# A change to a kernel

A Trainium2 kernel in raw Bass. Each change is traced through the code before it is run; then its result is given, and at the end why.

## The inputs

From the reference program:

~~~python
D_MODEL = 1024
BATCH = 1
SEQ = 256
DEPTH = 2
CHUNK = 64
MEM_LEN = 256
Q_BLOCK = 128
N_MIXERS = 2
DA_HEADS = 6
DA_HEAD_DIM = 64
DA_WIDTH = DA_HEADS * 2 * DA_HEAD_DIM
HG_HEADS = 6
HG_KEY_DIM = 128
HG_VAL_DIM = 128
HG_KEY_WIDTH = HG_HEADS * HG_KEY_DIM
HG_VAL_WIDTH = HG_HEADS * HG_VAL_DIM
MEM_HEADS = 4
MEM_HEAD_DIM = 64
MEM_WIDTH = MEM_HEADS * MEM_HEAD_DIM
MIX_WIDTH = DA_WIDTH + MEM_WIDTH
D_FF_DENSE = 2816
N_EXPERTS = 8
TOP_K = 2
D_FF_EXPERT = 3584
EPS = 1e-6
MASK_VALUE = -1e30
N_A = (DEPTH + 1) // 2
N_B = DEPTH // 2
F32 = jnp.float32
DEPTH_2 = 1
D_MIX = D_MODEL
GLA_HEADS = 4
GLA_DV = (D_MIX // 2) // GLA_HEADS
GLA_DK = GLA_DV // 2
GLA_GATE_RANK = 16
GLA_TAU = 16.0
GLA_CHUNK = 64
MOBA_HEADS = 8
MOBA_HD = (D_MIX - GLA_HEADS * GLA_DV) // MOBA_HEADS
MOBA_BLOCK = 256
MOBA_TOPK = 3
MOBA_QCHUNK = 8
REL_BUCKETS = 32
REL_MAX_DIST = 128
D_FF = 4 * D_MODEL
N_ADA = 6
GLA_QK_W = GLA_HEADS * GLA_DK
GLA_V_W = GLA_HEADS * GLA_DV
D_IN = sum(IN_WIDTHS)
def setup_inputs(seed=0):
    out = dict(first_inputs(seed))
    for name, value in second_inputs(seed + 1).items():
        if name != "x":
            out[name + "_2"] = value
    return out
def setup_inputs(seed=0):
    import zlib
    import numpy as np
    out = dict(_drawn_inputs(seed))
    spreads = {}
    factors = {'a_lam_k1': 3.059,
     'a_lam_q2': 3.217,
     'a_subln': 6.119,
     'a_mem_norm': 8.0,
     'b_norm_mix': 4.196,
     'b_out_norm': 8.0,
     'b_mem_norm': 8.0,
     'dense_norm': 4.298,
     'b_gla_gate_2': 3.188,
     'g_gla_out_2': 3.45,
     'moe_norm': 8.0}
    for name, (base, spread) in spreads.items():
        noise = np.random.default_rng([zlib.crc32(name.encode()), seed]).standard_normal(out[name].shape)
        drawn = base * np.exp(spread * noise) if base else spread * noise
        out[name] = __import__('jax').numpy.asarray(drawn.astype(out[name].dtype))
    for name, factor in factors.items():
        out[name] = (out[name] * factor).astype(out[name].dtype)
    return out
~~~

## The kernel

This version passes the check below. Parts that the changes do not touch are left out, as marked.

~~~python
from contextlib import ExitStack
import numpy as np
import concourse.bass as bass
from concourse import mybir
F32 = mybir.dt.float32
F32R = mybir.dt.float32r
BF16 = mybir.dt.bfloat16
I32 = mybir.dt.int32
U32 = mybir.dt.uint32
ALU = mybir.AluOpType
ACT = mybir.ActivationFunctionType
AX = mybir.AxisListType
P = 128
SEQ = 256
TILES = SEQ // P
D = 1024
KC = D // P
# ... lines 18 to 24 left out
HG_HEADS = 6
# ... lines 26 to 34 left out
GLA_TAU = 16.0
MOBA_PAIRS = 4
BUCKETS = 32
# ... lines 38 to 43 stand in the diff
SPLIT = 2
HID = 256
DENSE_STEPS = FF_DENSE // HID
EXPERT_STEPS = FF_EXPERT // HID
FF2_STEPS = FF2 // HID
# ... lines 49 to 53 left out
C_ALL = C_BEFORE + EXPERTS * EXPERTS
# ... lines 55 to 83 left out
class Signals:
    def __init__(self, who, semaphore, numbers):
        self.who, self.semaphore, self.numbers = who, semaphore, numbers
        self.name, self.sem, self.n = None, None, 0
    def stage(self, name):
        self.name = f"{self.who}_{name}"
        self.sem, self.n = self.semaphore(self.name), 0
# ... lines 91 to 98 left out
    def last(self):
        return self.sem, self.n
def program(nc, A, consts, buckets, out, semaphores, numbers, known, stages, capacity):
    ctx = ExitStack()
    def sb(name, shape, dt=F32, stack=ctx):
        return stack.enter_context(nc.sbuf_tensor(name, shape, dt))
    def semaphore(name):
        if name not in semaphores:
            semaphores[name] = ctx.enter_context(nc.semaphore(name))
        return semaphores[name]
    def at(*label):
        if known is None:
            return semaphore("prep_dry"), 1
        name, n = known[label]
        return semaphore(name), n
    with ctx:
        raw = sb("raw", [P, RING, UNIT])
        w_hi = sb("w_hi", [P, SPLIT, UNIT], F32R)
        w_lo = sb("w_lo", [P, SPLIT, UNIT], F32R)
        x = sb("x", [P, TILES, D])
        gain = sb("gain", [P, 2, D])
        hT_hi = sb("hT_hi", [P, KC, SEQ], F32R)
        hT_lo = sb("hT_lo", [P, KC, SEQ], F32R)
        con = sb("con", [P, C_ALL])
# ... lines 123 to 128 stand in the diff
        sums = sb("sums", [P, 2, 4])
        headsq = sb("headsq", [P, TILES * HG_HEADS])
        neg_lam = sb("neg_lam", [P, 4])
        lb = sb("lb", [P, 4, HG_HEADS])
        b_gate = sb("b_gate", [P, 2])
        flag = sb("flag", [P, 2], I32)
        ident = con[:, C_IDENT:C_IDENT + P]
        over = ExitStack()
        proj = sb("proj", [P, TILES, 3584], F32, over)
        work = sb("work", [P, 9728], F32, over)
# ... lines 139 to 152 left out
        w_router = sb("w_router", [P, KC, EXPERTS], F32, over)
# ... lines 154 to 158 left out
        chosen = sb("chosen", [P, TILES, EXPERTS], F32, over)
        share = sb("share", [P, TILES, EXPERTS], F32, over)
        share2 = sb("share2", [P, TILES, EXPERTS], F32, over)
# ... lines 162 to 173 stand in the diff
        hid2_hi = sb("hid2_hi", [P, 3, 2, SEQ], F32R, over)
        hid2_lo = sb("hid2_lo", [P, 3, 2, SEQ], F32R, over)
# ... lines 176 to 193 stand in the diff
            def __init__(self, name, first=0, credit=0):
                self.first, self.credit = first, credit
                self.landed = [semaphore(f"{name}landed{i}") for i in range(RING)]
                self.hi = semaphore(f"{name}hi_ready")
                self.lo = semaphore(f"{name}lo_ready")
                self.hi_used = semaphore(f"{name}unit_hi_used")
                self.used = semaphore(f"{name}unit_used")
        ring = Ring("")
        more_ring = Ring("more_", G["experts"], RING)
# ... lines 203 to 210 stand in the diff
        block = ctx.enter_context(nc.Block())
        def wide(ap):
# ... lines 213 to 219 stand in the diff
        W_down = A["moe_w_down"].rearrange("l e (k p) n -> p (l e) k n", p=P)
        W_ff1 = wide(A["w_ff1_2"])
        W_ff2 = wide(A["w_ff2_2"])
        def columns(n):
            return [(c, min(512, n - c)) for c in range(0, n, 512)]
        COLS = {"kv_a": columns(512), "kv_b": columns(512), "a_in": columns(3 * DA_W + 256),
                "a_out": columns(D), "b_in": columns(4 * HG_W + 256), "b_out": columns(D),
                "in_2": [(0, 512), (512, 512), (1024, 512), (1552, 512), (2064, 512), (2576, 512)],
                "out_2": columns(D)}
        def repeat(eng, n, body):
            with eng.Fori(0, n) as i:
                body(i)
# ... lines 232 to 237 left out
        def part(buf, start, *dims):
            n = int(np.prod(dims))
            names = "abc"[:len(dims)]
            pattern = "p (" + " ".join(names) + ") -> p " + " ".join(names)
            return buf[:, start:start + n].rearrange(pattern, **dict(zip(names, dims)))
# ... lines 243 to 273 left out
        class Decayed:
# ... lines 275 to 289 left out
            def rows(self, h):
# ... lines 291 to 306 left out
        class Loop:
            def __init__(self, name):
                self.gated = semaphore(f"{name}_gated")
                self.hidden = semaphore(f"{name}_hidden")
                self.turned = semaphore(f"{name}_hidden_turned")
                self.hid_hi = semaphore(f"{name}_hidden_hi")
                self.hid_lo = semaphore(f"{name}_hidden_lo")
        class ExpertLoop(Loop):
            def __init__(self, name):
                super().__init__(name)
                self.picked = semaphore(f"{name}_picked")
                self.pick_turned = semaphore(f"{name}_pick_turned")
                self.staged = semaphore(f"{name}_pick_staged")
                self.pickT = semaphore(f"{name}_pickT")
                self.gathered = semaphore(f"{name}_gathered")
                self.slots_hi = semaphore(f"{name}_slots_hi")
                self.slots_lo = semaphore(f"{name}_slots_lo")
                self.y_hi = semaphore(f"{name}_y_hi")
                self.y_lo = semaphore(f"{name}_y_lo")
                self.scattered = semaphore(f"{name}_scattered")
                self.added = semaphore(f"{name}_added")
        dense_loop = Loop("dense")
# ... lines 329 to 334 stand in the diff
                pool.wait_ge(*at(tag, "before", level if level > 1 else 0))
                if level > 0:
# ... lines 337 to 341 left out
                pool.tensor_tensor(o, a, b, ALU.mult).then_inc(S(tag, "keys", level), 1)
        assert EXPERT_STEPS % 2 == 0 and EXPERT_STEPS * 3 % RING == 0
# ... lines 344 to 359 left out
        def _(sp):
            def load(R, g, rounds, src, split):
                before = g - R.first - RING + 1 + R.credit
                if before > 0:
                    sp.wait_ge(R.hi, before + RING * rounds)
                    sp.wait_ge(R.lo, before + RING * rounds)
                dst = split(raw[:, g % RING, :])
                for n in range(2):
                    if split is two:
                        d, c = dst[:, :, n, :], src[:, :, n, :]
                    else:
                        k = dst.shape[1] // 2
                        d, c = dst[:, n * k:(n + 1) * k, :], src[:, n * k:(n + 1) * k, :]
                    sp.dma_start(d, c).then_inc(R.landed[g % RING], 16)
            def half(n):
                return lambda u: u[:, 0:4 * n].rearrange("p (k n) -> p k n", k=4)
# ... lines 376 to 405 left out
            if have("experts"):
                def experts(R):
# ... lines 408 to 420 left out
                    def first():
# ... lines 422 to 435 left out
                    expert_order(sp, first,
                                 lambda e, i: one_round(NEXT_ROUND, PER_EXPERT * e + i, e, i + 1), tail,
                                 lambda e: one_round(NEXT_FIRST, PER_EXPERT * e, e + 1, 0))
                experts(ring)
# ... lines 440 to 457 stand in the diff
                load(ring, G["in_2"] + 12, 0, W["in_2"][:, :, 1536:1552],
                     lambda u: u[:, 0:KC * GLA_RANK].rearrange("p (k n) -> p k n", k=KC))
            if have("out_2"):
                for j in range(2):
                    load_block("out_2", j)
            if have("ff_2"):
                def ff_up(g, rounds, step):
                    load(ring, g, rounds, W_ff1[:, :, bass.ds(step * HID, HID)],
                         lambda u: u.rearrange("p (k n) -> p k n", k=KC))
# ... lines 467 to 476 left out
                repeat(sp, FF2_STEPS // 3, ff_steps)
                ff_up(G["ff_2"] + 30, 0, 15)
                ff_down(G["ff_2"] + 31, 0, 15)
        @block.gpsimd
        def _(pool):
            S = Signals("pool", semaphore, numbers)
# ... lines 483 to 488 stand in the diff
                n = uses[0]
                name = GAINS[n]
                src = A[name]
                if len(src.shape) == 2:
                    src = src[0]
                if n >= 2:
                    pool.wait_ge(*at("gain used", n - 2))
                pool.dma_start(gain[:, n % 2, 0:src.shape[0]], src.partition_broadcast(P)).then_inc(gain_in[n % 2], 16)
# ... lines 497 to 502 left out
            pool.dma_start(relx[0:BUCKETS, :], A["rel_bias_2"]).then_inc(loaded["rel"], 16)
            pool.dma_start(onehot, buckets).then_inc(loaded["rel"], 16)
            pool.dma_start(x[:, :, :], A["x"][0].rearrange("(t p) d -> p t d", p=P)).then_inc(loaded["x"], 16)
            lam4 = lam_place()
            for n, name in enumerate(("a_lam_q1", "a_lam_q2", "a_lam_k1", "a_lam_k2")):
                pool.dma_start(lam4[:, n, :], A[name][0].partition_broadcast(P)).then_inc(loaded["lam"], 16)
            pool.dma_start(lb[:, 0, :], A["b_lb_logits"].rearrange("l (h p) -> p (l h)", p=P),
# ... lines 510 to 515 stand in the diff
                load_gain()
            if have("diff"):
                load_gain()
            if have("dense"):
                load_gain()
# ... lines 521 to 526 stand in the diff
                pool.wait_ge(*at("b_out", "added", 1))
                pool.dma_start(w_router[:, :, :], A["moe_router"].rearrange("l (k p) e -> p (l k) e", p=P)).then_inc(loaded["router"], 16)
                load_gain()
# ... lines 530 to 539 stand in the diff
                load_gain()
                tree_keys(pool, S, "gla")
            if have("moba"):
                pool.wait_ge(rel_stored, 16)
                for i in range(MOBA_PAIRS):
# ... lines 545 to 548 left out
                    for m in range(2):
                        src = bass.AP(rel_rows.tensor, (2 * i + m) * 2 * SEQ, [[1, P], [P, TILES], [1, SEQ]])
                        pool.dma_start(bias_place(i)[:, m], src).then_inc(loaded[f"bias{i % 2}"], 16)
# ... lines 552 to 563 left out
        def _(act):
            S = Signals("scalar", semaphore, numbers)
            S.stage("prep")
            def split_hi(R, g, rounds, n=UNIT):
                u = g - R.first
                act.wait_ge(R.landed[g % RING], 32 * (u // RING + 1) + 32 * rounds)
                before = u - SPLIT + 1 + R.credit
                if before > 0:
                    act.wait_ge(R.hi_used, before + RING * rounds)
                    act.wait_ge(R.lo, before + RING * rounds)
                act.activation(w_hi[:, g % SPLIT, 0:n], raw[:, g % RING, 0:n], ACT.Copy).then_inc(R.hi, 1)
            def norm(tag, src, junk, *waits):
                for w in waits:
                    act.wait_ge(*w)
                for t in range(TILES):
                    sq = act.activation(junk[:, t, 0:D], src[:, t, :], ACT.Square, accum_out=sumsq[:, t:t + 1])
                sq.then_inc(S(tag, "squares"), 1)
                act.wait_ge(*at(tag, "variance"))
                act.activation(rstd[:, :], sumsq[:, :], ACT.Sqrt).then_inc(S(tag, "deviation"), 1)
            def turn_split(tag, unit):
                act.wait_ge(ring.used, unit) if unit else None
                for n in range(4):
                    act.wait_ge(*at(tag, "turned", n))
                    act.activation(flat(hT_hi[:, 2 * n:2 * n + 2, :]), bank[6 + n % 2][:, :], ACT.Copy)\
                       .then_inc(S(tag, "hi", n), 1)
# ... lines 589 to 593 left out
            def product(name, dst):
                def leave(j):
                    c, n = COLS[name][j]
                    act.wait_ge(ring.used, G[name] + 2 * j + 2)
                    for t in range(TILES):
                        out_ = act.activation(dst[:, t, c:c + n], bank[2 * ((B[name] + j) % 3) + t][:, 0:n], ACT.Copy)
                    out_.then_inc(block_out, 1)
# ... lines 601 to 628 left out
            def decayed_out(d):
                act.wait_ge(*at(d.tag, "level", LEVELS + 1))
                done = 0
# ... lines 632 to 640 left out
            def mlp_round(R, L, g, rounds, step, nt, n):
                def silu(p):
                    act.wait_ge(R.used, g - R.first + R.credit + 2 * p + 2 + RING * rounds)
                    for t in range(nt):
                        act.activation(gated[:, p, t, :], bank[2 * p + t][:, 0:HID], ACT.Silu).then_inc(L.gated, 1)
# ... lines 646 to 651 left out
                split_hi(R, g, rounds)
                split_hi(R, g + 1, rounds)
                split_hi(R, g + 2, rounds)
                silu(0)
                if n == 2:
                    split_hi(R, g + 3, rounds)
                hidden_hi(0)
                if n == 2:
                    split_hi(R, g + 4, rounds)
# ... lines 661 to 666 stand in the diff
            act.activation(lb[:, 1, :], lb[:, 1, :], ACT.Exp).then_inc(S("lb exp"), 1)
            act.wait_ge(*at("rel product"))
            act.activation(rel_places()[2], bank[0][0:8, :], ACT.Copy).then_inc(S("rel rows"), 1)
            if have("memory"):
                S.stage("memory")
                norm("norm_kv_a", mix, proj, (loaded["mem"], 16))
                turn_split("norm_kv_a", 0)
                product("kv_a", kv[:, 0])
                norm("norm_kv_b", mix, proj, at("norm_kv_a", "turned", 3))
                turn_split("norm_kv_b", G["kv_b"])
                product("kv_b", kv[:, 1])
            if have("a_in"):
                S.stage("a_in")
                norm("norm_a", x, mix, (loaded["x"], 16), at("norm_kv_b", "h"))
# ... lines 681 to 686 left out
            if have("a_mem"):
                S.stage("a_mem")
# ... lines 689 to 694 stand in the diff
                S.stage("dense")
                norm("norm_dense", x, mix, at("a_out", "added", 1))
                turn_split("norm_dense", G["dense"])
                repeat(act, DENSE_STEPS // 2,
# ... lines 699 to 701 left out
            if have("b_in"):
                S.stage("b_in")
                norm("norm_b", x, mix, at("dense", "added"))
                turn_split("norm_b", G["b_in"])
# ... lines 706 to 711 stand in the diff
                    act.activation(flat(hgrn.after)[:, n * 512:(n + 1) * 512], bank[6 + n % 2][:, :], ACT.Sigmoid)
                    act.activation(flat(hgrn.k)[:, n * 512:(n + 1) * 512], bank[6 + n % 2][:, :], ACT.Sigmoid, scale=-1.0)\
                       .then_inc(S("hgrn_f", "taken", n), 1)
                g_cols = proj[:, :, 3 * HG_W:4 * HG_W]
                act.activation(g_cols, g_cols, ACT.Silu).then_inc(S("hgrn", "silu"), 1)
# ... lines 717 to 725 left out
            if have("route"):
# ... lines 727 to 729 left out
                act.activation(flat(moe_h_hi[:, :, :]), flat(mix[:, :, :]), ACT.Copy).then_inc(S("route", "h_hi"), 1)
                act.wait_ge(*at("route", "gap"))
                act.activation(ratio[:, 1, :], ratio[:, 0, :], ACT.Exp).then_inc(S("route", "exp"), 1)
            if have("experts"):
                S.stage("experts")
                def experts(R, L):
                    def silu(p, step, units, rounds):
                        act.wait_ge(R.used, units - R.first + R.credit + RING * rounds)
                        act.activation(gated[:, p, 0, :], bank[2 * p][:, 0:HID], ACT.Silu).then_inc(L.gated, 1)
                    def hidden_hi(p, step):
                        act.wait_ge(L.turned, step + 1)
                        act.activation(hid_hi[:, p, :, 0:P], bank[2 * p][:, 0:HID].rearrange("p (k s) -> p k s", k=2),
                                       ACT.Copy).then_inc(L.hid_hi, 1)
# ... lines 743 to 761 left out
                    def stage_pick(n):
                        act.wait_ge(L.pick_turned, n)
                        act.activation(staged[:, :], bank[1][:, 0:TILES * P], ACT.Copy).then_inc(L.staged, 1)
                    def first():
# ... lines 766 to 770 left out
                    def tail(e, last):
# ... lines 772 to 789 left out
                        act.wait_ge(R.used, TAIL + (4 if last else 5) - R.first + R.credit + RING * r)
                        for k in range(2):
                            c = act.activation(y_hi[:, k * 512:(k + 1) * 512], bank[4 + k][:, :], ACT.Copy)
                        c.then_inc(L.y_hi, 1)
                    expert_order(act, first,
                                 lambda e, i: one_round(NEXT_ROUND, PER_EXPERT * e + i, EXPERT_STEPS * e + 2 * i + 2, True),
                                 tail,
                                 lambda e: one_round(NEXT_FIRST, PER_EXPERT * e, EXPERT_STEPS * e + EXPERT_STEPS, False))
                experts(ring, expert_loop)
# ... lines 799 to 820 stand in the diff
                act.wait_ge(ring.used, G["in_2"] + 13)
                for t in range(TILES):
                    c = act.activation(proj2[:, t, 1536:1552], bank[2 * ((B["in_2"] + 6) % 3) + t][:, 0:GLA_RANK], ACT.Copy)
                c.then_inc(block_out, 1)
            if have("gla"):
# ... lines 826 to 829 left out
                act.activation(gla_rankT(), bank[6][0:GLA_RANK, 0:SEQ], ACT.Copy).then_inc(S("gla", "rankT"), 1)
                act.wait_ge(*at("gla", "gate"))
                act.wait_ge(loaded["bgate"], 16)
# ... lines 833 to 841 left out
                act.activation(gr_cols, gr_cols, ACT.Silu).then_inc(S("gla", "silu"), 1)
# ... lines 843 to 879 left out
        def _(dve):
            S = Signals("vector", semaphore, numbers)
            S.stage("prep")
            def f32(ap):
                return ap.bitcast(F32)
            def split_lo(R, g, rounds, n=UNIT):
                u = g - R.first
                dve.wait_ge(R.hi, u + 1 + R.credit + RING * rounds)
                before = u - SPLIT + 1 + R.credit
                if before > 0:
                    dve.wait_ge(R.used, before + RING * rounds)
                dve.tensor_tensor(w_lo[:, g % SPLIT, 0:n], raw[:, g % RING, 0:n], f32(w_hi[:, g % SPLIT, 0:n]),
                                  ALU.subtract).then_inc(R.lo, 1)
# ... lines 893 to 895 left out
            def norm(tag, src, dst, n, ada_at=None):
                dve.wait_ge(*at(tag, "squares"))
                dve.tensor_scalar(sumsq[:, :], sumsq[:, :], 1.0 / D, EPS, ALU.mult, ALU.add).then_inc(S(tag, "variance"), 1)
                g = gain_row(n)
                if ada_at is not None:
                    scale = ada[:, ada_at + 1, :]
                    dve.scalar_tensor_tensor(out=scale, in0=scale, scalar=1.0, in1=g, op0=ALU.add, op1=ALU.mult)\
                       .then_inc(S("gain used", n), 1)
                    g = scale
                dve.wait_ge(*at(tag, "deviation"))
                dve.reciprocal(rstd[:, :], rstd[:, :]).then_inc(S(), 1)
                dve.wait_ge(*S.last())
                for t in range(TILES):
                    h = dve.scalar_tensor_tensor(out=dst[:, t, 0:D], in0=src[:, t, :], scalar=rstd[:, t:t + 1], in1=g,
                                                 op0=ALU.mult, op1=ALU.mult)
                if ada_at is None:
                    h.then_inc(S(tag, "h"), 1)
                    S.also("gain used", n)
                    return
                h.then_inc(S(), 1)
                dve.wait_ge(*S.last())
                for t in range(TILES):
                    h = dve.tensor_tensor(dst[:, t, 0:D], dst[:, t, 0:D], ada[:, ada_at, :], ALU.add)
                h.then_inc(S(tag, "h"), 1)
# ... lines 920 to 924 left out
            def product(name, added, gate=None):
                def add(j):
# ... lines 927 to 1100 left out
            def add_mlp(label, units, gate=None):
                dve.wait_ge(ring.used, units)
                for t in range(TILES):
                    for n in range(2):
                        c = slice(n * 512, (n + 1) * 512)
                        y = bank[4 + 2 * t + n][:, :]
                        if gate is not None:
                            dve.tensor_tensor(mix[:, t, c], y, gate[:, c], ALU.mult).then_inc(S(), 1)
# ... lines 1109 to 1112 left out
            dve.wait_ge(loaded["lam"], 64)
            lam4 = lam_place()
            dve.tensor_tensor(lam4[:, 0:2, :], lam4[:, 0:2, :], lam4[:, 2:4, :], ALU.mult).then_inc(S(), 1)
            dve.wait_ge(*S.last())
            dve.tensor_reduce(neg_lam[:, 0:2], lam4[:, 0:2, :], AX.X, ALU.add).then_inc(S("lam sums"), 1)
            dve.wait_ge(loaded["lb"], 16)
            dve.tensor_tensor(lb[:, 1, :], lb[:, 0, :], lb[:, 0, :], ALU.subtract).then_inc(S("lb shifted"), 1)
            dve.wait_ge(*at("lam exp"))
            dve.tensor_tensor(neg_lam[:, 2:3], neg_lam[:, 1:2], neg_lam[:, 0:1], ALU.subtract).then_inc(S(), 1)
            dve.wait_ge(*S.last())
            dve.tensor_scalar(neg_lam[:, 2:3], neg_lam[:, 2:3], -LAM_INIT, None, ALU.add).then_inc(S(), 1)
            dve.wait_ge(*at("lb exp"))
            dve.reciprocal(lb[:, 2, :], lb[:, 1, :]).then_inc(S(), 1)
            dve.wait_ge(*S.last())
            dve.tensor_tensor(lb[:, 1, :], lb[:, 1, :], lb[:, 2, :], ALU.mult).then_inc(S(), 1)
            dve.wait_ge(*S.last())
            dve.tensor_tensor(lb[:, 2, :], lb[:, 1, :], lb[:, 1, :], ALU.subtract).then_inc(S(), 1)
            dve.wait_ge(*S.last())
            dve.tensor_scalar(lb[:, 3, :], lb[:, 2, :], -1.0, 1.0, ALU.mult, ALU.add).then_inc(S(), 1)
# ... lines 1132 to 1170 left out
            if have("hgrn"):
# ... lines 1172 to 1175 left out
                dve.tensor_tensor(hgrn.after, hgrn.after, high, ALU.mult).then_inc(S(), 1)
                dve.wait_ge(*S.last())
                dve.tensor_tensor(hgrn.after, hgrn.after, low, ALU.add).then_inc(S(), 1)
# ... lines 1179 to 1188 left out
                turn_split("mix_b")
                product("b_out", True)
            if have("route"):
# ... lines 1192 to 1198 stand in the diff
                dve.wait_ge(*at("route", "logits"))
                dve.tensor_copy(flat(logits[:, :, :]), bank[0][:, 0:TILES * EXPERTS]).then_inc(S(), 1)
                dve.wait_ge(*S.last())
                for t in range(TILES):
                    l = logits[:, t, :]
                    other = l.unsqueeze(1).broadcast_to([P, EXPERTS, EXPERTS])
                    own = l.unsqueeze(2).broadcast_to([P, EXPERTS, EXPERTS])
# ... lines 1206 to 1211 left out
                dve.tensor_tensor(ratio[:, 0, :], best[:, :, 1], best[:, :, 0], ALU.subtract).then_inc(S("route", "gap"), 1)
                before = con[:, C_BEFORE:C_BEFORE + 64].unsqueeze(1).broadcast_to([P, TILES, 64])
                dve.tensor_tensor(pairs_eq[:, :, :], pairs_eq[:, :, :], before, ALU.mult).then_inc(S(), 1)
                dve.wait_ge(*S.last())
                dve.tensor_tensor(pairs_eq[:, :, :], pairs_eq[:, :, :], pairs_gt[:, :, :], ALU.add).then_inc(S(), 1)
                dve.wait_ge(*S.last())
                dve.tensor_reduce(flat(rank[:, :, :]), pairs_eq[:, :, :].rearrange("p t (e f) -> p (t e) f", e=EXPERTS),
                                  AX.X, ALU.add).then_inc(S(), 1)
# ... lines 1220 to 1224 left out
                dve.tensor_scalar(ratio[:, 2, :], ratio[:, 1, :], 1.0, None, ALU.add).then_inc(S(), 1)
# ... lines 1226 to 1228 left out
                dve.tensor_tensor(ratio[:, 3, :], ratio[:, 1, :], ratio[:, 2, :], ALU.mult).then_inc(S(), 1)
# ... lines 1230 to 1234 left out
                dve.tensor_tensor(share[:, :, :], share[:, :, :], share2[:, :, :], ALU.add).then_inc(S(), 1)
                dve.wait_ge(*S.last())
                dve.tensor_scalar(share2[:, :, :], chosen[:, :, :], -1000.0, 1000.0, ALU.mult, ALU.add).then_inc(S(), 1)
# ... lines 1238 to 1243 left out
                dve.tensor_scalar(place[:, 1], place[:, 0], -float(capacity), None, ALU.add).then_inc(S(), 1)
                dve.tensor_reduce(counts[:, EXPERTS:EXPERTS + 1], counts[:, 0:EXPERTS], AX.X, ALU.max).then_inc(S(), 1)
                dve.wait_ge(*S.last())
                if capacity < P:
                    dve.tensor_scalar(share2[:, :, :], place[:, 0], capacity - 0.5, 1000.0, ALU.is_gt, ALU.mult).then_inc(S(), 1)
                    dve.wait_ge(*S.last())
                    dve.tensor_tensor(place[:, 0], place[:, 0], share2[:, :, :], ALU.add).then_inc(S(), 1)
# ... lines 1251 to 1254 left out
            if have("experts"):
                S.stage("experts")
                def experts(R, L, again):
# ... lines 1258 to 1261 left out
                    def hidden_lo(p, step):
                        dve.wait_ge(L.hid_hi, step + 1)
                        dve.tensor_tensor(hid_lo[:, p, :, 0:P], bank[2 * p][:, 0:HID].rearrange("p (k s) -> p k s", k=2),
                                          f32(hid_hi[:, p, :, 0:P]), ALU.subtract).then_inc(L.hid_lo, 1)
# ... lines 1266 to 1275 left out
                    def add(e, j):
# ... lines 1277 to 1308 left out
                    def first():
# ... lines 1310 to 1350 left out
                with dve.If(more > 0):
                    dve.sem_inc(more_ring.lo, RING)
                    dve.wait_ge(expert_loop.added, EXPERTS + 1)
                    experts(more_ring, more_loop, 1)
                    dve.wait_ge(more_loop.added, EXPERTS + 1)
                dve.wait_ge(expert_loop.added, EXPERTS + 1)
                dve.memset(headsq[:, :], 1.0).then_inc(S("experts done"), 1)
# ... lines 1358 to 1385 stand in the diff
            if have("gla"):
                S.stage("gla")
                dve.wait_ge(*at("gla", "f"))
                decayed(gla)
                head_norm("gla", GLA_HEADS, part(work2, 0, TILES, GLA_W), 10, at("gla", "out"),
# ... lines 1391 to 1399 left out
            if have("ff_2"):
# ... lines 1401 to 1403 left out
                def hidden(p, step, unit, rounds):
                    dve.wait_ge(ring.used, unit + 1 + RING * rounds)
# ... lines 1406 to 1408 left out
                    dve.tensor_tensor(h, h, bank[p][:, :], ALU.mult).then_inc(ff_loop.hidden, 1)
                def hidden_lo(p, step):
                    hi, lo = (flat(z[:, p]).rearrange("p (k t s) -> p t k s", k=2, t=TILES) for z in (hid2_hi, hid2_lo))
                    dve.wait_ge(ff_loop.hid_hi, step + 1)
                    dve.tensor_tensor(lo, bank[p][:, :].rearrange("p (t k s) -> p t k s", k=2, t=TILES), f32(hi),
                                      ALU.subtract).then_inc(ff_loop.hid_lo, 1)
# ... lines 1415 to 1442 left out
        def _(pe):
            S = Signals("tensor", semaphore, numbers)
            S.stage("prep")
            def consume(R, g, rounds, products):
                u = g - R.first
                s = g % SPLIT
                pe.wait_ge(R.hi, u + 1 + R.credit + RING * rounds)
                for out_, terms, start, stop in products:
                    for n, (hi, lo, c, w) in enumerate(terms):
                        pe.matmul(out_, hi, w_hi[:, s, c:c + w], start=(start and n == 0), stop=False, skip_group_check=True)
                        mm = pe.matmul(out_, lo, w_hi[:, s, c:c + w], start=False, stop=False, skip_group_check=True)
                mm.then_inc(R.hi_used, 1)
                pe.wait_ge(R.lo, u + 1 + R.credit + RING * rounds)
                for out_, terms, start, stop in products:
                    for n, (hi, lo, c, w) in enumerate(terms):
                        mm = pe.matmul(out_, hi, w_lo[:, s, c:c + w], start=False, stop=(stop and n == len(terms) - 1),
                                       skip_group_check=True)
                mm.then_inc(R.used, 1)
            def columns_terms(h, t, n):
                return [(hT_hi[:, 4 * h + k, t * P:(t + 1) * P], hT_lo[:, 4 * h + k, t * P:(t + 1) * P], k * n, n)
                        for k in range(4)]
# ... lines 1464 to 1592 left out
            pe.wait_ge(loaded["con"], 16)
            pe.wait_ge(loaded["rel"], 32)
            pe.matmul(bank[0][0:8, :], relx, onehot, start=True, stop=True).then_inc(S("rel product"), 1)
            pe.wait_ge(*at("zero"))
            if have("memory"):
                S.stage("memory")
                pe.wait_ge(*at("rel rows"))
# ... lines 1600 to 1644 left out
            if have("route"):
                S.stage("route")
                turn_split("norm_moe", mix, at("norm_moe", "h"))
                pe.wait_ge(loaded["router"], 16)
                for t in range(TILES):
                    for k in range(KC):
                        for half in range(2):
                            mm = pe.matmul(bank[0][:, t * EXPERTS:(t + 1) * EXPERTS], model_xs(half, k, t).bitcast(F32),
# ... lines 1653 to 1659 stand in the diff
                        mm = pe.matmul(bank[1][:, c * EXPERTS:(c + 1) * EXPERTS], w, chosen[:, t, :],
                                       start=(n == 0), stop=(n == len(terms) - 1))
                mm.then_inc(S("route", "order"), 1)
            if have("experts"):
                S.stage("experts")
                pe.wait_ge(*at("route", "h_lo"))
                def experts(R, L):
# ... lines 1667 to 1710 left out
                    def first():
# ... lines 1712 to 1745 left out
                experts(ring, expert_loop)
                pe.wait_ge(*at("overflow"))
                more = pe.value_load(flag[0:1, 0:1], min_val=0, max_val=1)
                with pe.If(more > 0):
                    pe.sem_inc(more_ring.hi_used, RING)
                    pe.sem_inc(more_ring.used, RING)
# ... lines 1752 to 1768 stand in the diff
                consume(ring, G["in_2"] + 12, 0,
                        [(bank[2 * (b % 3) + t][:, 0:GLA_RANK],
                          [(model_xs(0, k, t), model_xs(1, k, t), k * GLA_RANK, GLA_RANK) for k in range(KC)], True, True)
                         for t in range(TILES)])
            if have("gla"):
                S.stage("gla")
                all_in = (block_out, B["in_2"] + 7)
# ... lines 1776 to 1778 left out
                pe.wait_ge(*at("gla_k", "taken", 0))
                for t in range(TILES):
# ... lines 1781 to 1787 stand in the diff
                mm.then_inc(S("gla", "gate"), 1)
                decayed(gla)
# ... lines 1790 to 1792 left out
            if have("out_2"):
                S.stage("out_2")
                turn_split("mix_2", mix, at("mix_2"))
# ... lines 1796 to 1837 left out
def build(nc, shapes, known=None, stages=STAGES, capacity=CAPACITY):
    A = {n: nc.dram_tensor(f"in_{n}", s, F32, kind="ExternalInput").ap() for n, s in shapes.items()}
# ... lines 1840 to 1856 left out
~~~

## The check

Each version is built for the chip and then run in the instruction-level simulator with its race detector on. The run must end, and the outputs must be finite and agree with the reference within bounds. A version can fail by a data race, a semaphore race, a deadlock, NaN or inf, wrong values, a read of memory that it has not written, or a refusal by the build. The simulator fills memory that was never written with NaN and refuses most reads of bytes that still belong to an earlier tile.

## Change 1, to the kernel above

~~~diff
--- before.py
+++ after.py
@@ -38,6 +38,7 @@
 MAX_DIST = 128
 FF2 = 4096
 N_ADA = 6
+ADA_BUFFERS = 3
 PAIR_SCALE = 64 ** -0.5
 UNIT = 2048
 RING = 6
@@ -123,6 +124,8 @@
         mix = sb("mix", [P, TILES, D])
         kv = sb("kv", [P, 2, TILES, 512])
         zero = sb("zero", [P, P], BF16)
+        ones = sb("ones", [P, P])
+        c_col = sb("c_col", [P, KC])
         sumsq = sb("sumsq", [P, TILES])
         rstd = sb("rstd", [P, TILES])
         top = sb("top", [P, 2, 4])
@@ -162,12 +165,10 @@
         place = sb("place", [P, 2, TILES, EXPERTS], F32, over)
         ratio = sb("ratio", [P, 4, TILES], F32, over)
         counts = sb("counts", [P, EXPERTS + 1], F32, over)
-        ones = sb("ones", [P, P], F32, over)
         over.close()
         ada = sb("ada", [P, N_ADA, D], F32, over)
         proj2 = sb("proj2", [P, TILES, 3088], F32, over)
         work2 = sb("work2", [P, 4096], F32, over)
-        c_col = sb("c_col", [P, KC], F32, over)
         w_gate = sb("w_gate", [GLA_RANK, 256], F32, over)
         over.close()
         ada_keep = sb("ada_keep", [P, N_ADA, D], F32, over)
@@ -176,18 +177,19 @@
         hid2 = sb("hid2", [P, 3, TILES, HID], F32, over)
         over.close()
         bank = [ctx.enter_context(nc.psum_tensor(f"bank{i}", [P, 512], F32)) for i in range(8)]
+        ada_parts = nc.dram_tensor("ada_parts", (P, N_ADA * D), F32, kind="Internal").ap()
         rel_rows = nc.dram_tensor("rel_rows", (2 * MOBA_PAIRS, 2 * SEQ), F32, kind="Internal").ap()
         G = {}
         g = 0
         for name, units in (("kv_a", 2), ("kv_b", 2), ("a_in", 10), ("a_out", 4), ("dense", 3 * DENSE_STEPS),
                             ("b_in", 14), ("b_out", 4), ("experts", 3 * EXPERT_STEPS * EXPERTS),
-                            ("ada", 24), ("in_2", 13), ("out_2", 4), ("ff_2", 2 * FF2_STEPS)):
+                            ("in_2", 13), ("out_2", 4), ("ff_2", 2 * FF2_STEPS)):
             G[name] = g
             g += units
         B = {}
         b = 0
         for name, blocks in (("kv_a", 1), ("kv_b", 1), ("a_in", 5), ("a_out", 2), ("b_in", 7), ("b_out", 2),
-                             ("ada", 12), ("in_2", 7), ("out_2", 2)):
+                             ("in_2", 7), ("out_2", 2)):
             B[name] = b
             b += blocks
         class Ring:
@@ -203,8 +205,13 @@
         block_out = semaphore("block_out")
         gain_in = [semaphore("gain_in0"), semaphore("gain_in1")]
         loaded = {n: semaphore(f"in_{n}") for n in
-                  ("con", "x", "mem", "lam", "rel", "lb", "router", "c", "b_ada", "bgate", "bias0", "bias1")}
+                  ("con", "x", "mem", "lam", "rel", "lb", "router", "c", "wgate", "bgate", "bias0", "bias1")}
         rel_stored = semaphore("rel_stored")
+        ada_ready = semaphore("ada_ready")
+        ada_in = [semaphore(f"ada_in{i}") for i in range(ADA_BUFFERS)]
+        ada_bias_in = semaphore("ada_bias_in")
+        ada_stored = semaphore("ada_stored")
+        ada_back = semaphore("ada_back")
         out_stored = semaphore("out_stored")
         def have(name):
             return name in stages
@@ -213,7 +220,7 @@
             return ap.rearrange("l (k p) n -> p (l k) n", p=P)
         W = {"kv_a": wide(A["a_w_mem_kv"]), "kv_b": wide(A["b_w_mem_kv"]), "a_in": wide(A["a_w_in"]),
              "a_out": wide(A["a_w_out"]), "b_in": wide(A["b_w_in"]), "b_out": wide(A["b_w_out"]),
-             "ada": wide(A["w_ada_2"]), "in_2": wide(A["w_in_2"]), "out_2": wide(A["w_out_2"])}
+             "in_2": wide(A["w_in_2"]), "out_2": wide(A["w_out_2"])}
         W_dense_up = A["dense_w_gate_up"].rearrange("l (k p) (two n) -> p (l k) two n", p=P, two=2)
         W_dense_down = wide(A["dense_w_down"])
         W_up = A["moe_w_gate_up"].rearrange("l e (k p) (two n) -> p (l e) k two n", p=P, two=2)
@@ -329,6 +336,37 @@
         expert_loop = ExpertLoop("expert")
         more_loop = ExpertLoop("more")
         ff_loop = Loop("ff")
+        def ada_sums(pool):
+            acc = part(work, 0, N_ADA, D)
+            rows = part(work, N_ADA * D, ADA_BUFFERS, D)
+            weights = wide(A["w_ada_2"])
+            pool.wait_ge(*at("mix_a"))
+            for a in range(N_ADA):
+                pool.memset(acc[:, a, :], 0.0).then_inc(ada_ready, 1)
+            pool.wait_ge(ada_ready, N_ADA)
+            pool.dma_start(work[0:1, 0:N_ADA * D], A["b_ada_2"]).then_inc(ada_bias_in, 16)
+            def load_row(k, n):
+                pool.dma_start(rows[:, n % ADA_BUFFERS, :], weights[:, bass.ds(k + n // N_ADA, 1), n % N_ADA * D:(n % N_ADA + 1) * D]
+                               .rearrange("p k n -> p (k n)")).then_inc(ada_in[n % ADA_BUFFERS], 16)
+            def row_block(k, last):
+                for a in range(N_ADA):
+                    ahead = a + ADA_BUFFERS - 1
+                    if not last or ahead < N_ADA:
+                        pool.wait_ge(ada_ready, N_ADA * k + N_ADA + a)
+                        load_row(k, ahead)
+                    pool.wait_ge(ada_in[a % ADA_BUFFERS], 32 * k + 16 * (a // ADA_BUFFERS + 1))
+                    pool.wait_ge(ada_ready, N_ADA * k + a + 1)
+                    pool.scalar_tensor_tensor(out=acc[:, a, :], in0=rows[:, a % ADA_BUFFERS, :], scalar=c_col[:, bass.ds(k, 1)],
+                                              in1=acc[:, a, :], op0=ALU.mult, op1=ALU.add).then_inc(ada_ready, 1)
+            for n in range(ADA_BUFFERS - 1):
+                load_row(0, n)
+            pool.wait_ge(ada_bias_in, 16)
+            pool.wait_ge(*at("ada", "c"))
+            with pool.Fori(0, KC - 1) as k:
+                row_block(k, False)
+            row_block(KC - 1, True)
+            pool.wait_ge(ada_ready, N_ADA * (KC + 1))
+            pool.dma_start(ada_parts, work[:, 0:N_ADA * D]).then_inc(ada_stored, 16)
         def tree_keys(pool, S, tag):
             d = hgrn if tag == "hgrn" else gla
             for level in range(LEVELS + 2):
@@ -440,18 +478,11 @@
                 sp.wait_ge(*at("overflow"))
                 more = sp.value_load(flag[0:1, 0:1], min_val=0, max_val=1)
                 with sp.If(more > 0):
-                    sp.wait_ge(ring.hi, G["ada"])
-                    sp.wait_ge(ring.lo, G["ada"])
+                    sp.wait_ge(ring.hi, G["in_2"])
+                    sp.wait_ge(ring.lo, G["in_2"])
                     experts(more_ring)
-                    sp.wait_ge(more_ring.hi, RING + G["ada"] - G["experts"])
-                    sp.wait_ge(more_ring.lo, RING + G["ada"] - G["experts"])
-            if have("ada"):
-                def ada_blocks(i):
-                    for j in range(3):
-                        for h in range(2):
-                            load(ring, G["ada"] + 2 * j + h, i,
-                                 W["ada"][:, 4 * h:4 * h + 4, bass.ds(i * 1536 + j * 512, 512)], half(512))
-                repeat(sp, 4, ada_blocks)
+                    sp.wait_ge(more_ring.hi, RING + G["in_2"] - G["experts"])
+                    sp.wait_ge(more_ring.lo, RING + G["in_2"] - G["experts"])
             if have("in_2"):
                 for j in range(6):
                     load_block("in_2", j)
@@ -483,6 +514,7 @@
             S.stage("main")
             pool.dma_start(con[:, :], consts).then_inc(loaded["con"], 16)
             pool.dma_start(mix[:, :, :], A["mem"][0].rearrange("(t p) d -> p t d", p=P)).then_inc(loaded["mem"], 16)
+            pool.memset(ones[:, :], 1.0)
             pool.memset(zero[:, :], 0.0).then_inc(S("zero"), 1)
             uses = [0]
             def load_gain():
@@ -510,6 +542,8 @@
                            allow_slow_non_contiguous=True).then_inc(loaded["lb"], 16)
             pool.dma_start(b_gate[:, :], A["b_gla_gate_2"].rearrange("l (g p) -> p (l g)", p=P),
                            allow_slow_non_contiguous=True).then_inc(loaded["bgate"], 16)
+            pool.dma_start(c_col[:, :], A["c_2"].rearrange("b (k p) -> p (b k)", p=P),
+                           allow_slow_non_contiguous=True).then_inc(loaded["c"], 16)
             pool.wait_ge(*at("rel rows"))
             pool.dma_start(rel_rows, relout).then_inc(rel_stored, 16)
             if have("a_in"):
@@ -521,6 +555,8 @@
             if have("b_in"):
                 load_gain()
             if have("hgrn"):
+                if have("ada"):
+                    ada_sums(pool)
                 load_gain()
                 tree_keys(pool, S, "hgrn")
             if have("route"):
@@ -530,10 +566,10 @@
             if have("ada"):
                 load_gain()
                 pool.wait_ge(*at("experts done"))
-                pool.dma_start(ada[:, :, :].rearrange("p a d -> p (a d)"), A["b_ada_2"][0].partition_broadcast(P)).then_inc(loaded["b_ada"], 16)
-                pool.dma_start(c_col[:, :], A["c_2"].rearrange("b (k p) -> p (b k)", p=P),
-                               allow_slow_non_contiguous=True).then_inc(loaded["c"], 16)
-                pool.dma_start(w_gate[:, :], A["w_gla_gate_2"][0]).then_inc(loaded["c"], 16)
+                pool.wait_ge(ada_stored, 16)
+                for a in range(N_ADA):
+                    pool.dma_start(ada[:, a, :], ada_parts[:, a * D:(a + 1) * D]).then_inc(ada_back, 16)
+                pool.dma_start(w_gate[:, :], A["w_gla_gate_2"][0]).then_inc(loaded["wgate"], 16)
             if have("in_2"):
                 load_gain()
             if have("gla"):
@@ -661,6 +697,11 @@
                     silu(1)
                     split_hi(R, g + 5, rounds)
                     hidden_hi(1)
+            def ada_out(first, end):
+                for j in range(first, end):
+                    act.wait_ge(*at("ada", "summed", j))
+                    act.activation(ada[:, j // 2, j % 2 * 512:(j % 2 + 1) * 512], bank[j % 6][:, :], ACT.Copy)\
+                       .then_inc(S("ada", "out", j), 1)
             act.wait_ge(*at("lam sums"))
             act.activation(neg_lam[:, 0:2], neg_lam[:, 0:2], ACT.Exp).then_inc(S("lam exp"), 1)
             act.wait_ge(*at("lb shifted"))
@@ -689,6 +730,8 @@
                 pairs(a_mem)
             if have("a_out"):
                 S.stage("a_out")
+                act.wait_ge(loaded["c"], 16)
+                act.activation(c_col[:, :], c_col[:, :], ACT.Silu).then_inc(S("ada", "c"), 1)
                 turn_split("mix_a", G["a_out"])
                 product("a_out", None)
             if have("dense"):
@@ -706,6 +749,8 @@
                 product("b_in", proj)
             if have("hgrn"):
                 S.stage("hgrn")
+                if have("ada"):
+                    act.wait_ge(ada_stored, 16)
                 turn_copy("hgrn_q", flat(hgrn.q), HG_W * TILES)
                 for n in range(HG_W * TILES // 512):
                     act.wait_ge(*at("hgrn_f", "turned", n))
@@ -799,22 +844,18 @@
                 act.wait_ge(*at("overflow"))
                 more = act.value_load(flag[0:1, 0:1], min_val=0, max_val=1)
                 with act.If(more > 0):
-                    act.wait_ge(ring.used, G["ada"])
+                    act.wait_ge(ring.used, G["in_2"])
                     act.sem_inc(more_ring.hi, RING)
                     experts(more_ring, more_loop)
-                    act.wait_ge(more_ring.used, RING + G["ada"] - G["experts"])
+                    act.wait_ge(more_ring.used, RING + G["in_2"] - G["experts"])
             if have("ada"):
                 S.stage("ada")
                 norm("norm_final", x, mix, at("experts done"))
-                act.wait_ge(loaded["c"], 32)
-                act.activation(c_col[:, :], c_col[:, :], ACT.Silu).then_inc(S(), 1)
-                act.wait_ge(*S.last())
-                act.activation(hT_hi[:, :, 0:P], c_col[:, :].unsqueeze(2).broadcast_to([P, KC, P]), ACT.Copy)\
-                   .then_inc(S("ada", "c_hi"), 1)
-                repeat(act, 4, lambda i: [split_hi(ring, G["ada"] + u, i) for u in range(RING)])
+                ada_out(0, 6)
             if have("in_2"):
+                norm("norm_2", x, mix, at("norm_final", "h"))
+                ada_out(6, 12)
                 S.stage("in_2")
-                norm("norm_2", x, mix, at("norm_final", "h"))
                 turn_split("norm_2", G["in_2"])
                 product("in_2", proj2)
                 split_hi(ring, G["in_2"] + 12, 0, KC * GLA_RANK)
@@ -1192,7 +1233,6 @@
                 S.stage("route")
                 norm("norm_moe", x, mix, 7)
                 turn_split("norm_moe")
-                dve.memset(ones[:, :], 1.0).then_inc(S("ones"), 1)
                 dve.wait_ge(*at("route", "h_hi"))
                 dve.tensor_tensor(flat(moe_h_lo[:, :, :]), flat(mix[:, :, :]), f32(flat(moe_h_hi[:, :, :])), ALU.subtract)\
                    .then_inc(S("route", "h_lo"), 1)
@@ -1358,28 +1398,11 @@
             if have("ada"):
                 S.stage("ada")
                 norm("norm_final", x, x, 8)
-                dve.wait_ge(*at("ada", "c_hi"))
-                dve.tensor_tensor(hT_lo[:, :, 0:P], c_col[:, :].unsqueeze(2).broadcast_to([P, KC, P]),
-                                  f32(hT_hi[:, :, 0:P]), ALU.subtract).then_inc(S("ada", "c_lo"), 1)
-                dve.wait_ge(loaded["b_ada"], 16)
-                ada_flat = ada[:, :, :].rearrange("p a d -> p (a d)")
-                def ada_blocks(i):
-                    def leave(j):
-                        dve.wait_ge(ring.used, G["ada"] + 2 * j + 2 + RING * i)
-                        c = ada_flat[:, bass.ds(i * 1536 + j * 512, 512)]
-                        dve.tensor_tensor(c, c, bank[2 * ((B["ada"] + j) % 3)][:, :], ALU.add).then_inc(block_out, 1)
-                    for u in range(4):
-                        split_lo(ring, G["ada"] + u, i)
-                    leave(0)
-                    for u in range(4, 6):
-                        split_lo(ring, G["ada"] + u, i)
-                    leave(1)
-                    leave(2)
-                repeat(dve, 4, ada_blocks)
-                dve.wait_ge(block_out, B["ada"] + 12)
+                dve.wait_ge(*at("ada", "out", 3))
             if have("in_2"):
                 S.stage("in_2")
                 norm("norm_2", x, mix, 9, 0)
+                dve.wait_ge(*at("ada", "out", 11))
                 turn_split("norm_2")
                 product("in_2", False)
                 split_lo(ring, G["in_2"] + 12, 0, KC * GLA_RANK)
@@ -1653,7 +1676,7 @@
                                            w_router[:, k, :], start=(k == 0 and half == 0), stop=(k == KC - 1 and half == 1))
                 mm.then_inc(S("route", "logits"), 1)
                 pe.wait_ge(*at("route", "chosen"))
-                pe.wait_ge(*at("ones"))
+                pe.wait_ge(*at("zero"))
                 later = con[:, C_LATER:C_LATER + P]
                 for c, terms in enumerate((((later, 0),), ((ones[:, :], 0), (later, 1)), ((ones[:, :], 0), (ones[:, :], 1)))):
                     for n, (w, t) in enumerate(terms):
@@ -1752,17 +1775,17 @@
                     experts(more_ring, more_loop)
             if have("ada"):
                 S.stage("ada")
-                pe.wait_ge(*at("ada", "c_lo"))
-                def ada_blocks(i):
-                    for j in range(3):
-                        b = B["ada"] + j
-                        pe.wait_ge(block_out, b - 2 + 3 * i)
-                        for h in range(2):
-                            consume(ring, G["ada"] + 2 * j + h, i, [(bank[2 * (b % 3)][:, :], columns_terms(h, 0, 512), h == 0, h == 1)])
-                repeat(pe, 4, ada_blocks)
+                pe.wait_ge(*at("experts done"))
+                for j in range(2 * N_ADA):
+                    pe.wait_ge(ada_back, 16 * (j // 2 + 1))
+                    if j >= 6:
+                        pe.wait_ge(*at("ada", "out", j - 6))
+                    pe.matmul(bank[j % 6][:, :], ones[:, :], ada[:, j // 2, j % 2 * 512:(j % 2 + 1) * 512], start=True, stop=True)\
+                      .then_inc(S("ada", "summed", j), 1)
             if have("in_2"):
                 S.stage("in_2")
                 turn_split("norm_2", mix, at("norm_2", "h"))
+                pe.wait_ge(*at("ada", "out", 11))
                 product("in_2")
                 b = B["in_2"] + 6
                 pe.wait_ge(block_out, b - 2)
@@ -1781,7 +1804,7 @@
                     mm = pe.transpose(bank[6][0:GLA_RANK, t * P:(t + 1) * P], proj2[:, t, 1536:1552], ident)
                 mm.then_inc(S("gla", "rank turned"), 1)
                 pe.wait_ge(*at("gla", "rankT"))
-                pe.wait_ge(loaded["c"], 32)
+                pe.wait_ge(loaded["wgate"], 16)
                 for grp in range(2):
                     mm = pe.matmul(bank[0][:, grp * SEQ:(grp + 1) * SEQ], w_gate[:, grp * P:(grp + 1) * P], gla_rankT(),
                                    start=True, stop=True)
~~~

### Trace

1. Hunks in order.
 - `ADA_BUFFERS = 3`. `ones` (512 B) and `c_col` (32 B) become permanent.
 - New DRAM `ada_parts` (128, 6144). "ada" leaves `G` (24 units) and `B` (12 blocks).
 - New semaphores: `ada_ready`, `ada_in[3]`, `ada_bias_in`, `ada_stored`, `ada_back`, `loaded["wgate"]`.
 - `ada_sums` on gpsimd uses `work[:, 0:9216]`.
 - sp loses `ada_blocks`; its limits become `G["in_2"]`.
 - gpsimd sets `ones`, loads `c_col` early, runs `ada_sums` before the hgrn gain, and later loads `ada` back with six DMAs.
 - act gains `ada_out`, an early Silu, and a wait on `ada_stored`.
 - dve loses its ada blocks and the `ones` memset, and waits on "out" 3 and 11.
 - pe waits on "zero" for `ones`, does 12 matmuls into banks 0 to 5, and waits on `wgate`.

2. Space and numbering. Permanent growth is 544 B, and the total cannot be formed because `C_ALL` and lines 139 to 158 are left out. Removing 24 units keeps every later ring slot: 24 is 0 mod `RING` and 0 mod `SPLIT`. Removing 12 blocks keeps b % 3. Previously four rounds of three blocks raised `block_out` by 12; both the increments and the offset go together. The sp and act overflow branches now use `G["in_2"]`, the end of experts. These agree.

3. Is `ones` written before pe reads it? `pool.memset(ones[:, :], 1.0)` has no increment; the next `pool.memset(zero...)` has one. Each Q7 core takes instructions in order and an instruction completes only when all eight cores finish, so completion of the zero memset implies that every core finished its share of `ones`. `pe.wait_ge(*at("zero"))` then covers it.

4. `ada_sums`, shapes. `acc` is 6 x 1024 at 0; `rows` is 3 x 1024 at 6144, ending at 9216 of 9728. `weights` is [P, 8, 6144], p inner of k, and `c_col` uses the same (k p) split. The source slice is [P, 1, 1024], flattened to [P, 1024]. The bias goes to partition 0 only, after `wait_ge(ada_ready, 6)`; the first sum waits on `ada_bias_in` 16. The `scalar_tensor_tensor` has SBUF fp32 operands and a [P, 1] scalar, so no PSUM rule on gpsimd is touched. The Trainium skill does not list that opcode for the engine.

5. `ada_sums`, loops by hand. Before the loop, rows 0 and 1 are in flight in slots 0 and 1.
 - k=0, a=0: wait `ada_ready` 6, load row 2 to slot 2; wait `ada_in[0]` 16; wait `ada_ready` 1; sum raises it to 7.
 - k=0, a=1: wait 7, so row 0 has been consumed; load row 3 to slot 0.
 - k=3, a=4: wait 28, which is 6 memsets plus 22 sums; load n=6, that is k=4, part 0, into slot 0, last read by a=3. Wait `ada_in[1]` 96+32=128, its eighth load. Right.
 - k=7: loads for a=0 to 3 only; a=5 waits `ada_in[2]` 224+32=256, its sixteenth load.
 Accumulator a at step k waits 6k+a+1, exactly its previous writer. The end waits 54 = 6+48. On each `ada_in` semaphore only one DMA is outstanding. All values are exact.

6. Does `work` belong to `ada_sums` then? It starts after "mix_a", and act waits `ada_stored` 16 before `turn_copy("hgrn_q", ...)`. Which earlier readers "mix_a" covers, where `gated` lies, and the first dve writes in hgrn are left out. No printed line shows an overlap. gpsimd holds nobody in a cycle: the b_in gain is loaded before it, "ada","c" comes from act at the start of a_out, and act's hgrn wait needs only gpsimd.

7. `c_col`: DMA, then `act.wait_ge(loaded["c"], 16)`, Silu with "c", then the gpsimd wait. Only one DMA now raises `loaded["c"]`, and `w_gate` has its own 16. Closed.

8. DRAM round trip. The store of `ada_parts` raises `ada_stored`; gpsimd waits 16 before reading back. "experts done" protects the overlaid `ada` bytes. The layout matches: column a*D onward goes to `ada[:, a, :]`.

9. Readback counts. The producer is:
 `for a in range(N_ADA): pool.dma_start(ada[:, a, :], ...).then_inc(ada_back, 16)`
 with no wait between the six. The consumer is `pe.wait_ge(ada_back, 16 * (j // 2 + 1))`. For j=0 the threshold is 16 while DMAs 0 to 5 may all be in flight. Is 16 necessarily the completion of DMA 0? Under the Trainium skill's DMA page, each of 16 SDMA engines posts its own +1 for each DMA, and nothing orders different engines. If engines 0 to 7 finish DMAs 0 and 1 while 8 to 15 have finished none, the count is 16 and partitions served by 8 to 15 still hold old bytes. Sharing one issuing queue does not close this; the page says exactly that such a wait can pass early.

10. Other thresholds: j=2 waits 32, j=4 waits 48, j=6 waits 64, j=8 waits 80. Each can be met by increments of later DMAs. Only j=10, waiting 96, is the full sum. The printed multi-DMA waits elsewhere take whole totals: `loaded["lam"]` 64, `loaded["rel"]` 32, and ring `landed` 32 per slot use. No other wait on `ada_back` orders the earlier matmuls, and pe issues j=0 right after its "experts done" wait. This suspicion stands: an ambiguous semaphore wait, with a possible early read of `ada` beneath it.

11. Remaining pe and act order. Matmul j writes bank j % 6; j=6 waits "out" 0, through j=11 waiting "out" 5. act does outs 0 to 5, norm_2, then 6 to 11. norm_2 needs "norm_final","h" and dve's variance. dve needs "out" 3, already given by act, so there is no cycle. `ada_out` overwrites `ada` half j only after "summed" j, which read that same half.

12. dve norm_2 uses `ada[:, 1]` and `ada[:, 0]`, halves j=0 to 3, covered by "out" 3. The all-ones product adds the 128 partial rows plus the bias of row 0 and spreads the result over partitions, so the arithmetic is right. pe and dve wait "out" 11 before the in_2 product, which frees banks 0 to 5. turn_split uses banks 6 and 7. Closed.

13. Weighing. Counts inside `ada_sums`, ring renumbering and bank reuse hold as printed. The fault met first is `ada_back`: six unordered DMAs on one semaphore, with waits at partial totals 16 to 80. The ambiguity is in the program on every schedule, whereas stale data would depend on timing. The forecast is that the race detector reports the semaphore wait; a data race on `ada` is the next likeliest report. The unseen owners of `work` leave a smaller doubt.

Verdict before the run: it fails with a semaphore race (chance of passing: 18 in 100).

### Result

The version was refused by the build.

~~~text
ValueError: I-1502: Engine Pool is invalid for TensorScalarPtr instruction. Must be DVE. A scalar_tensor_tensor runs only on the Vector engine (DVE), and the compiler refuses the program. Use nc.vector.scalar_tensor_tensor
  line 511, in program: @block.gpsimd
  line 559, in _: ada_sums(pool)
  line 366, in ada_sums: row_block(k, False)
  line 359, in row_block: pool.scalar_tensor_tensor(out=acc[:, a, :], in0=rows[:, a % ADA_BUFFERS, :], scalar=c_col[:, bass.ds(k, 1)],
~~~

## Trying a fix

The message, complete, refuses `pool.scalar_tensor_tensor` in `row_block`: its TensorScalarPtr instruction must be on DVE. The traced kernel lines 366 and 359 are that call in `ada_sums`, which change 1 added on gpsimd; step 4 noted the opcode but judged no refusal. A repair that keeps the work on gpsimd must supply the multiply-add with an opcode Pool takes. `tree_keys` already uses `pool.tensor_tensor`, so a multiply by broadcast `c_col`, in place in `rows`, then an add into `acc` keeps the work on gpsimd, as the change meant. The add needs a wait on the product, and each sum now raises `ada_ready` twice: 6 memsets plus 12k + 2a before sum a of step k, 102 at the end. No other printed Pool line uses the opcode. Separately, step 9's partial `ada_back` thresholds are hidden behind the refusal and need the full 96.

~~~diff
--- before.py
+++ after.py
@@ -353,10 +353,11 @@
                     ahead = a + ADA_BUFFERS - 1
                     if not last or ahead < N_ADA:
-                        pool.wait_ge(ada_ready, N_ADA * k + N_ADA + a)
+                        pool.wait_ge(ada_ready, 2 * N_ADA * k + N_ADA + 2 * a)
                         load_row(k, ahead)
                     pool.wait_ge(ada_in[a % ADA_BUFFERS], 32 * k + 16 * (a // ADA_BUFFERS + 1))
-                    pool.wait_ge(ada_ready, N_ADA * k + a + 1)
-                    pool.scalar_tensor_tensor(out=acc[:, a, :], in0=rows[:, a % ADA_BUFFERS, :], scalar=c_col[:, bass.ds(k, 1)],
-                                              in1=acc[:, a, :], op0=ALU.mult, op1=ALU.add).then_inc(ada_ready, 1)
+                    row = rows[:, a % ADA_BUFFERS, :]
+                    pool.tensor_tensor(row, row, c_col[:, bass.ds(k, 1)].broadcast_to([P, D]), ALU.mult).then_inc(ada_ready, 1)
+                    pool.wait_ge(ada_ready, 2 * N_ADA * k + N_ADA + 2 * a + 1)
+                    pool.tensor_tensor(acc[:, a, :], acc[:, a, :], row, ALU.add).then_inc(ada_ready, 1)
             for n in range(ADA_BUFFERS - 1):
                 load_row(0, n)
@@ -366,5 +367,5 @@
                 row_block(k, False)
             row_block(KC - 1, True)
-            pool.wait_ge(ada_ready, N_ADA * (KC + 1))
+            pool.wait_ge(ada_ready, N_ADA * (2 * KC + 1))
             pool.dma_start(ada_parts, work[:, 0:N_ADA * D]).then_inc(ada_stored, 16)
         def tree_keys(pool, S, tag):
@@ -1778,5 +1779,5 @@
                 pe.wait_ge(*at("experts done"))
                 for j in range(2 * N_ADA):
-                    pe.wait_ge(ada_back, 16 * (j // 2 + 1))
+                    pe.wait_ge(ada_back, 16 * N_ADA)
                     if j >= 6:
                         pe.wait_ge(*at("ada", "out", j - 6))
~~~

Both new instructions are `tensor_tensor` on SBUF fp32, a form gpsimd already runs. The wait between them counts every earlier increment, so it also orders the accumulator, and the load wait still follows the last read of its slot. The final count is 6 + 96 = 102. The full `ada_back` total leaves no uncounted increment. No space is added. Remaining risks are the broadcast of a dynamic slice, the unseen owners of `work`, and the SBUF total. Chance of passing: 70 in 100.

The patched version passed the check.

The run confirms that the build accepts both `tensor_tensor` forms and that the 102 count holds; it was not run on a chip. The patch cures the refused opcode and keeps the sums on gpsimd. The `ada_back` hunk was not tested alone, so no run shows that it was needed. It gives up an overlap: the first matmul now waits for all six read-back DMAs, where separate semaphores could release each part.

## Why change 1 failed

The deciding rule comes from the build: a `scalar_tensor_tensor`, which the message names as a TensorScalarPtr instruction, runs only on the Vector engine, wherever its operands lie. Before the change, the printed `scalar_tensor_tensor` calls stood on `dve`. With the broadcast, `c_col` becomes an ordinary tensor input, so a `tensor_tensor` can take it, and the arithmetic is the same multiply and add in two instructions.

The trace in hindsight. Step 4 went wrong. It examined the right instruction, raised a doubt about its opcode, and went on as if placement in SBUF and fp32 operands closed the point. The printed code gave the warning: every other `scalar_tensor_tensor` shown is called on `dve`, while the printed two-input arithmetic on `pool` is `tensor_tensor`. The new line was the only one of its kind and needed its own verdict.

The suspicion in steps 9 and 10 was not run, because no program was built. It agrees with the Trainium skill's page "DMA: Bandwidth & Descriptors". The increments of DMA 1 are ordered neither after the wait for 16 nor after the increments of DMA 0, so they race with that wait. The patched version waits for the whole total instead. Step 10 names only j=10 at the full total; j=11 waits 96 as well. Step 13 wrongly forecast that this fault would be met first: a refusal by the build comes before any simulator finding. The counts in step 5 recount correctly for one increment per sum.

To carry over. When a change moves arithmetic to gpsimd, check each instruction form against the engine before tracing semaphores: `scalar_tensor_tensor` is Vector only, while `tensor_tensor` with a broadcast operand, as in this fp32 multiply, builds there.
